# A change to a kernel

A Trainium2 kernel in raw Bass. Each change is traced through the code before it is run; then its result is given, and at the end why.

## The inputs

From the reference program:

~~~python
D_MODEL = 1024
BATCH = 1
SEQ = 1024
DEPTH = 1
CHUNK = 64
HEAD_DIM = 64
RMS_EPS = 1e-6
NEG_INF = -1e30
A_HEADS = 8
A_KV_HEADS = 2
A_GROUP = A_HEADS // A_KV_HEADS
A_WINDOW = 128
A_WIN_CHUNKS = A_WINDOW // CHUNK
A_WIDTH = A_HEADS * HEAD_DIM
B_HEADS = 4
B_VDIM = 2 * HEAD_DIM
B_WIDTH = B_HEADS * B_VDIM
B_QBLOCK = 128
MIX_WIDTH = A_WIDTH + B_WIDTH
A_Q_COLS = A_HEADS * HEAD_DIM
A_K_COLS = A_KV_HEADS * HEAD_DIM
A_V_COLS = A_KV_HEADS * HEAD_DIM
A_G_COLS = A_WIDTH
B_Q_COLS = B_HEADS * 2 * HEAD_DIM
B_K_COLS = B_HEADS * 2 * HEAD_DIM
B_V_COLS = B_WIDTH
B_G_COLS = B_WIDTH
IN_WIDTH = A_Q_COLS + A_K_COLS + A_V_COLS + A_G_COLS + B_Q_COLS + B_K_COLS + B_V_COLS + B_G_COLS
kernel_name = "hybrid_swa_sink_diffattn_alibi_sandwich"
_drawn_inputs = setup_inputs
def setup_inputs(seed: int = 0) -> dict:
    key = jax.random.key(seed)
    ks = jax.random.split(key, 12)
    f32 = jnp.float32
    return {
        "x": jax.random.normal(ks[0], (BATCH, SEQ, D_MODEL), f32),
        "w_in": jax.random.normal(ks[1], (DEPTH, D_MODEL, IN_WIDTH), f32) * D_MODEL ** -0.5,
        "w_out": jax.random.normal(ks[2], (DEPTH, MIX_WIDTH, D_MODEL), f32) * MIX_WIDTH ** -0.5,
        "pre_norm_g": 1.0 + 0.05 * jax.random.normal(ks[3], (DEPTH, D_MODEL), f32),
        "post_norm_g": 1.0 + 0.05 * jax.random.normal(ks[4], (DEPTH, D_MODEL), f32),
        "sinks": 0.5 * jax.random.normal(ks[5], (DEPTH, A_HEADS), f32),
        "lambda_q1": 0.1 * jax.random.normal(ks[6], (DEPTH, HEAD_DIM), f32),
        "lambda_k1": 0.1 * jax.random.normal(ks[7], (DEPTH, HEAD_DIM), f32),
        "lambda_q2": 0.1 * jax.random.normal(ks[8], (DEPTH, HEAD_DIM), f32),
        "lambda_k2": 0.1 * jax.random.normal(ks[9], (DEPTH, HEAD_DIM), f32),
        "subln_g": 1.0 + 0.05 * jax.random.normal(ks[10], (DEPTH, B_VDIM), f32),
    }
def setup_inputs(seed=0):
    import zlib
    import numpy as np
    out = dict(_drawn_inputs(seed))
    spreads = {}
    factors = {'sinks': 8.0, 'lambda_q1': 3.073, 'lambda_k2': 8.0}
    for name, (base, spread) in spreads.items():
        noise = np.random.default_rng([zlib.crc32(name.encode()), seed]).standard_normal(out[name].shape)
        drawn = base * np.exp(spread * noise) if base else spread * noise
        out[name] = __import__('jax').numpy.asarray(drawn.astype(out[name].dtype))
    for name, factor in factors.items():
        out[name] = (out[name] * factor).astype(out[name].dtype)
    return out
~~~

## The kernel

This version passes the check below. Parts that the changes do not touch are left out, as marked.

~~~python
import math
import concourse.bass as bass
from concourse import mybir
P = 128
SEQ, D_MODEL = 1024, 1024
CHUNK, HEAD_DIM = 64, 64
EPS = 1e-6
MASKED = -1e30
A_HEADS, A_KV = 8, 2
A_PAIRS = A_HEADS // A_KV
A_WIDTH = A_HEADS * HEAD_DIM
B_HEADS, B_WIDTH = 4, 512
TILES = SEQ // P
KT = D_MODEL // P
CHUNKS = SEQ // CHUNK
HALF = 512
LAMBDA_INIT = 0.8 - 0.6 * math.exp(-0.3 * 0)
SCALE = 1.0 / math.sqrt(HEAD_DIM)
# ... lines 19 to 26 left out
VG = V_WIDTH // 2
UNITS = [("qB", 0), ("kB", 0), ("qB", 1), ("kA", 0), ("kB", 1), ("qB", 2), ("qA", 0), ("kB", 2),
         ("qA", 1), ("qA", 2), ("qA", 3), ("qB", 3), ("kB", 3), ("gB", 0), ("gB", 1), ("gB", 2),
         ("gA", 0), ("gA", 1), ("gA", 2), ("gA", 3), ("gB", 3)]
NU = len(UNITS)
GATES = [n for n, (kind, _) in enumerate(UNITS) if kind in ("gA", "gB")]
PLAIN = [n for n, (kind, _) in enumerate(UNITS) if kind in ("qA", "kA")]
STACKED = [n for n, (kind, _) in enumerate(UNITS) if kind in ("qB", "kB")]
B_ORDER = [0, 2, 1, 3]
PASSES = 3
PIECES = 6
KP = KT * PASSES // PIECES
RAW, SPLIT = 2, 3
# ... lines 40 to 49 stand in the diff
                 + [4, 7, 7, 6, 3, 6, 5, 5] + [6, 1, 5])
# ... lines 51 to 57 stand in the diff
    return 2.0 ** (-8.0 * (h + 1) / B_HEADS)
def make_schedule():
    steps, later, held = [], [], []
    pieces = [(n, half, p) for n in range(NU) for half in range(2) for p in range(PIECES)]
    at = 0
    def take(count):
        nonlocal at
        for n, half, p in pieces[at:at + count]:
# ... lines 66 to 75 left out
        at = min(at + count, len(pieces))
# ... lines 77 to 83 left out
    order = [("b", u) for u in range(3 * TILES)] + [("a", c) for c in range(CHUNKS)]
    order += [("b", u) for u in range(3 * TILES, B_UNITS)]
    place = {unit: n for n, unit in enumerate(order)}
# ... lines 87 to 92 left out
    for slot in range(len(order) + 3):
        kind, now = order[slot] if slot < len(order) else (None, None)
        count = PIECES_BESIDE[slot]
        last = order[slot - 1] if 0 < slot <= len(order) else (None, None)
        if last[0] == "b":
            steps.append(("b_mix", last[1]))
        before = order[slot - 2] if 2 <= slot < len(order) + 2 else (None, 0)
# ... lines 100 to 105 left out
        first = [(f"{which}_transpose", unit, 0) if which == "b" else ("a_transpose", unit)
                 for which, unit in turning[:1]]
# ... lines 108 to 112 left out
        if slot in SCORES_FIRST:
            first.reverse()
        steps += first[:1]
        if slot in PIECE_BETWEEN and len(first) == 2:
# ... lines 117 to 120 left out
        for n, (which, unit) in enumerate(turning):
# ... lines 122 to 138 left out
            if which == "b" and unit % 4 == 3:
                steps.append(("b_square", unit // 4))
        if kind == "b" and not turning:
            steps.append(("b_exp", now))
        take(1)
        count -= 1
        vector_parts()
# ... lines 146 to 165 stand in the diff
                 lambda_q2, lambda_k2, subln_g, out):
    F32, F32R = mybir.dt.float32, mybir.dt.float32r
# ... lines 168 to 170 left out
    def place(name, at_kb, shape, dtype=F32):
        return nc.alloc_sbuf_tensor_at(name, shape, dtype, offset=base + int(at_kb * KB))
    hT_hi = place("hT_hi", 0, [P, KT, SEQ], F32R)
    hT_lo = place("hT_lo", 32, [P, KT, SEQ], F32R)
    w_raw = place("w_raw", 64, [P, RAW, KT, P])
# ... lines 176 to 190 left out
    out_B = place("out_B", 164.25, [P, B_HEADS, SEQ])
    qT_A = place("qT_A", 180.25, [P, 2, CHUNKS, 2, CHUNK])
# ... lines 193 to 196 left out
    gate = place("gate", 203.75, [P, HALF])
    junk = place("junk", 205.75, [P, P])
    small = place("small", 206.25, [P, 352])
    wv_raw = place("wv_raw", 120, [P, KT, V_WIDTH])
    x_in = place("x_in", 140, [P, XS, D_MODEL])
    wv_hi = place("wv_hi", 152, [P, KT, V_WIDTH], F32R)
# ... lines 203 to 214 stand in the diff
        assert taken[0] <= 352
        return small[:, taken[0] - width:taken[0]]
# ... lines 217 to 219 left out
    min_b = column(2 * B_UNITS)
    sum_b = column(2 * B_UNITS)
    inv_b = column(2 * B_UNITS)
    mix_b = column(B_UNITS)
    square_b = column(4)
    mean_b = column(4)
    rms_b = column(4)
# ... lines 227 to 235 left out
    neg_sink = column(A_PAIRS)
    neg_slope = column(A_PAIRS)
    q_scale = column(A_PAIRS)
    sub_g = column(1)
    out_g = column(1)
    lam_dot = column(2)
# ... lines 242 to 267 stand in the diff
    half_made = sem("half_made")
    consts_made = sem("consts_made")
# ... lines 270 to 284 left out
    w_hi_ready = sem("w_hi_ready")
    w_lo_ready = sem("w_lo_ready")
    projected = sem("projected")
# ... lines 288 to 291 left out
    gate_done = sem("gate_done")
    gated = sem("gated")
    b_scored = sem("b_scored")
    b_biased = sem("b_biased")
# ... lines 296 to 299 left out
    b_valued = sem("b_valued")
# ... lines 301 to 304 left out
    turned_full = sem("turned_full")
    turned_read = sem("turned_read")
    mixed_read = sem("mixed_read")
# ... lines 308 to 311 left out
    a_summed = sem("a_summed")
    a_inverted = sem("a_inverted")
# ... lines 314 to 320 stand in the diff
    y_squared = sem("y_squared")
    y_meaned = sem("y_meaned")
    y_rooted = sem("y_rooted")
    y_weighted = sem("y_weighted")
    y_added = sem("y_added")
    def x_turned_at(t):
        return scores[:, 1024 * (t % 2):1024 * (t % 2) + 1024].rearrange("p (k c) -> p k c", c=P)
    def by_chunk(tokens):
        return tokens.rearrange("p (c q) -> p c q", q=CHUNK)
    def a_half(j, half):
# ... lines 331 to 341 stand in the diff
        return t + 2 if t or part is None else part + 1
    def halves_done(kind, index, half):
        return 2 * UNITS.index((kind, index)) + half + 1
    def plain_count(kind, index, half):
        return 2 * PLAIN.index(UNITS.index((kind, index))) + half + 1
    def stack_count(n, half):
        parts = [2 if UNITS[m][0] == "qB" else 4 for m in STACKED]
        at = STACKED.index(n)
        return 2 * sum(parts[:at]) + parts[at] * (half + 1)
    turned_users = [s for s in SCHEDULE
# ... lines 352 to 354 left out
    mixed_users = [s for s in SCHEDULE if s[0] == "a_values" or s[0] == "b_values" and s[1] % 4 == 3]
    def mixed_before(step):
        at = SCHEDULE.index(step)
# ... lines 358 to 361 left out
    def gate_count(n, half):
        return 2 * GATES.index(n) + half + 1
    def proj_user(n, half):
        return 2 * TILES + 2 * n + half
    def wait_proj_free(engine, filling):
        before = filling - 2
# ... lines 368 to 372 left out
        n, half = divmod(before - 2 * TILES, 2)
        if n in GATES:
            engine.wait_ge(gate_done, gate_count(n, half))
        elif n in STACKED:
            engine.wait_ge(stack_lo, stack_count(n, half))
        else:
            engine.wait_ge(plain_stored, plain_count(*UNITS[n], half))
    w_cols = w_in[0].rearrange("(k p) e -> p k e", p=P)
    def unit_columns(n):
        kind, i = UNITS[n]
        if kind == "kA":
            return [(AK, P)]
        if kind in ("qA", "gA"):
# ... lines 386 to 404 stand in the diff
        def _(sp):
            def load_x(t):
                if t >= XS:
                    sp.wait_ge(x_turned, tile_count(t - XS))
                sp.dma_start(x_in[:, t % XS, :], x[0, t * P:(t + 1) * P, :]).then_inc(x_loaded[t % XS], 16)
            load_x(0)
            sp.dma_start(pre_g[:, :], pre_norm_g[0:1, :].to_broadcast([P, D_MODEL])).then_inc(pre_g_loaded, 16)
# ... lines 412 to 420 left out
            def load_small():
                sp.dma_start(sink_in, sinks[0:1, :].to_broadcast([P, A_HEADS])).then_inc(small_loaded, 16)
                sp.dma_start(sub_g, subln_g.rearrange("a e -> e a")).then_inc(small_loaded, 16)
                for v, vector in enumerate((lambda_q1, lambda_k1, lambda_q2, lambda_k2)):
                    sp.dma_start(lam_in[:, v, 0:HEAD_DIM],
                                 vector[0:1, :].to_broadcast([P, HEAD_DIM])).then_inc(small_loaded, 16)
            def load_w(n):
                if n >= RAW:
                    sp.wait_ge(w_hi_ready, n - RAW + 1)
                    sp.wait_ge(w_lo_ready, n - RAW + 1)
                to = 0
                for first, count in unit_columns(n):
# ... lines 433 to 452 stand in the diff
                    load_w(t - 5)
                if t == 5:
                    load_small()
            sp.wait_ge(pads_made, 1)
            sp.wait_ge(v_stored, 2 * TILES)
            a_cols = slice(B_WIDTH, V_WIDTH)
            sp.dma_start(v_shift[CHUNK:P, :, :], v_sb[0:CHUNK, :, a_cols]).then_inc(v_shifted, 16)
            sp.dma_start(v_shift[0:CHUNK, 1:TILES, :],
# ... lines 461 to 478 stand in the diff
                pool.wait_ge(w_hi_ready, n + 1)
                nc.gpsimd.tensor_tensor(w_lo[:, n % SPLIT], w_raw[:, n % RAW],
                                        w_hi[:, n % SPLIT].bitcast(F32), ALU.subtract).then_inc(w_lo_ready, 1)
            def root(out_, in_, width, done):
                nc.gpsimd.tensor_tensor(out_, in_, neg_half[:, 0:width], ALU.pow).then_inc(done, 1)
# ... lines 484 to 489 left out
            for t in range(TILES):
# ... lines 491 to 495 left out
                if t == 0:
                    pool.wait_ge(wv_hi_ready, 1)
                    k, cols = slice(0, 4), slice(0, VG)
                    nc.gpsimd.tensor_tensor(wv_lo[:, k, cols], wv_raw[:, k, cols], wv_hi[:, k, cols].bitcast(F32),
                                            ALU.subtract).then_inc(wv_lo_first, 1)
                if t == 2:
                    nc.gpsimd.iota(dist_b[:, :], [[-1, SEQ]], base=SEQ - P, channel_multiplier=1,
                                   allow_small_or_imprecise_dtypes=True).then_inc(dist_made, 1)
                    nc.gpsimd.iota(dist_a[:, 1, :], [[-1, P]], base=CHUNK, channel_multiplier=1,
                                   allow_small_or_imprecise_dtypes=True).then_inc(dist_made, 1)
                if t == TILES - 1:
                    for n in (0, 1):
                        low_weights(n)
# ... lines 509 to 519 stand in the diff
                    nc.gpsimd.tensor_scalar(mean_b, square_b, 1.0 / P, EPS, ALU.mult,
                                            ALU.add).then_inc(b_meaned, 1)
# ... lines 522 to 524 left out
                    root(rms_b, mean_b, 4, b_rooted)
                elif step == "a_weights":
                    c = i[0]
                    pool.wait_ge(a_inverted, c + 1)
# ... lines 529 to 538 stand in the diff
                act.wait_ge(wv_loaded[ready], 16)
                nc.scalar.activation(wv_hi[:, k, cols], wv_raw[:, k, cols], ACT.Copy).then_inc(wv_hi_ready, 1)
            def high_h(t, part=0):
                k = feature_parts(t)[part]
                act.wait_ge(x_turned, tile_count(t, part))
                nc.scalar.activation(hT_hi[:, k, t * P:(t + 1) * P], x_turned_at(t)[:, k],
                                     ACT.Copy).then_inc(h_hi_ready, 1)
# ... lines 546 to 582 left out
                    act.wait_ge(consts_made, 2)
                    nc.scalar.activation(lam_exp, lam_dot, ACT.Exp).then_inc(lam_exped, 1)
# ... lines 585 to 595 stand in the diff
                    source = proj[:, proj_user(n, half) % 2, :]
                    tokens = slice(HALF * half, HALF * half + HALF)
                    act.wait_ge(projected, 2 * n + half + 1)
                    if kind == "qB":
                        for m in range(2):
                            own = slice(HEAD_DIM * m, HEAD_DIM * (m + 1))
                            nc.scalar.activation(q_stack[head][m][own, tokens], source[own, :], ACT.Copy,
                                                 scale=SCALE / slope_b(head)).then_inc(stack_hi, 1)
# ... lines 604 to 661 left out
                elif step == "a_scores":
                    c = i[0]
                    s = 4 * (c % 2)
                    for j in range(A_PAIRS):
                        w = a_weights[:, c % 2, j, :]
                        act.wait_ge(a_biased, 4 * c + j + 1)
                        nc.scalar.activation(w, w, ACT.Exp, scale=-1.0, bias=min_a[:, s + j:s + j + 1],
                                             accum_out=sum_a[:, s + j:s + j + 1]).then_inc(a_exped, 1)
                    act.wait_ge(a_sinked, c + 1)
                    nc.scalar.activation(sink_w[:, s:s + 4], sink_arg[:, s:s + 4], ACT.Exp).then_inc(a_exped, 1)
                elif step == "a_transpose":
# ... lines 673 to 675 left out
                    else:
                        act.wait_ge(b_valued, 3 * TILES)
                    act.wait_ge(turned_full, turned_count("a_transpose", c))
# ... lines 679 to 709 stand in the diff
                if t == 0:
                    dve.wait_ge(pre_g_loaded, 16)
                dve.wait_ge(x_scaled, t + 1)
                for k in feature_parts(t):
                    cols = slice(P * k.start, P * k.stop)
                    nc.vector.scalar_tensor_tensor(x_in[:, t % XS, cols], x_in[:, t % XS, cols],
                                                   x_scale[:, t:t + 1], pre_g[:, cols], ALU.mult,
                                                   ALU.mult).then_inc(x_normed, 1)
            def low_h(t):
                tokens = slice(P * t, P * t + P)
# ... lines 720 to 779 left out
            for step, *i in SCHEDULE:
# ... lines 781 to 799 left out
                elif step == "gate":
# ... lines 801 to 803 left out
                    tokens = slice(HALF * half, HALF * half + HALF)
# ... lines 805 to 807 left out
                    nc.vector.scalar_tensor_tensor(gate[:, :], gate[:, :], 1.0, source,
                                                   ALU.add, ALU.mult).then_inc(gate_done, 1)
                    dve.wait_ge(gate_done, g + 1)
                    if kind == "gB":
                        dve.wait_ge(turned_read, turned_count("b_finish_transpose", 2 * head + half))
# ... lines 813 to 823 stand in the diff
                    dve.wait_ge(b_exped, 2 * u + 2)
                    pair = slice(2 * u, 2 * u + 2)
                    nc.vector.reciprocal(inv_b[:, pair], sum_b[:, pair]).then_inc(b_inverted, 1)
                    dve.wait_ge(b_inverted, u + 1)
                    nc.vector.tensor_scalar(mix_b[:, u:u + 1], sum_b[:, 2 * u:2 * u + 1],
                                            inv_b[:, 2 * u + 1:2 * u + 2], neg_lam, ALU.mult,
                                            ALU.mult).then_inc(b_ratio, 1)
                    dve.wait_ge(b_ratio, u + 1)
                    for first in range(0, keys, HALF):
                        part = slice(first, min(first + HALF, keys))
# ... lines 834 to 883 left out
                elif step == "a_weights":
# ... lines 885 to 887 left out
                    nc.vector.tensor_tensor(total_a[:, s:s + 4], sum_a[:, s:s + 4], sink_w[:, s:s + 4],
                                            ALU.add).then_inc(a_summed, 1)
                    dve.wait_ge(a_summed, c + 1)
                    nc.vector.reciprocal(inv_a[:, s:s + 4], total_a[:, s:s + 4]).then_inc(a_inverted, 1)
                elif step == "a_values":
                    c = i[0]
                    dve.wait_ge(a_valued, c + 1)
                    nc.vector.tensor_scalar(qT_A[:, :, c],
# ... lines 896 to 931 stand in the diff
                if t >= 2:
                    pe.wait_ge(h_lo_ready, tile_count(t - 2))
                for part, ks in enumerate(feature_parts(t)):
                    pe.wait_ge(x_normed, tile_count(t, part))
                    for k in range(ks.start, ks.stop):
                        at = 1024 * (t % 2) + P * k
                        last = nc.tensor.transpose(scores[:, at:at + P], x_in[:, t % XS, P * k:P * k + P],
# ... lines 939 to 978 left out
            for step, *i in SCHEDULE:
# ... lines 980 to 1058 left out
                elif step == "a_transpose":
# ... lines 1060 to 1062 left out
                    for j in range(A_PAIRS):
                        last = nc.tensor.transpose(turned[:, P * j:P * j + P], a_weights[:, c % 2, j, :],
                                                   ident[:, :])
                    last.then_inc(turned_full, 1)
                elif step == "a_values":
                    c = i[0]
                    pe.wait_ge(turned_read, turned_count("a_transpose", c))
                    pe.wait_ge(mixed_read, mixed_before((step, *i)))
                    for h in range(2):
                        part = slice(HEAD_DIM * h, HEAD_DIM * (h + 1))
                        v = v_sb[:, c // 2, B_WIDTH:V_WIDTH] if c % 2 else v_shift[:, c // 2, :]
# ... lines 1074 to 1096 stand in the diff
    import concourse.bacc as bacc
    import numpy as np
# ... lines 1099 to 1107 left out
~~~

## The check

Each version is built for the chip and then run in the instruction-level simulator with its race detector on. The run must end, and the outputs must be finite and agree with the reference within bounds. A version can fail by a data race, a semaphore race, a deadlock, NaN or inf, wrong values, a read of memory that it has not written, or a refusal by the build. The simulator fills memory that was never written with NaN and refuses most reads of bytes that still belong to an earlier tile.

## Change 1, to the kernel above

~~~diff
--- before.py
+++ after.py
@@ -40,10 +40,15 @@
 XS = 3
 WARM_UP = 24
 WV_AT = 5
-Y_PARTS = 3
-WO_RAW = 4
-OLDEST = NU % SPLIT
 FIRST_PIECES = 24
+PAIRS = TILES // 2
+HALF_K = KT // 2
+PRODUCTS = 7
+P1, P2, P6, P7, P5, P3, P4 = range(PRODUCTS)
+Y_ORIGINALS = {P1: (0, 0), P2: (1, 0), P4: (1, 1)}
+SUM_S1, SUM_S2, SUM_S3, SUM_S4 = range(1, 5)
+DIF_T1, DIF_T2, DIF_T4, DIF_T3 = range(1, 5)
+OUT_SLOTS = 3
 B_UNITS = B_HEADS * TILES
 PIECES_BESIDE = ([9, 4, 3, 4, 4, 5, 3, 7] + [5, 5, 2, 3, 6, 5, 2, 8] + [5, 5, 3, 4, 3, 5, 3, 6]
                  + [5, 3, 3, 1, 1, 4, 3, 4, 3, 2, 2, 4, 3, 2, 3, 2]
@@ -51,7 +56,7 @@
 SCORES_FIRST = {1, 2, 3, 10, 11, 17, 18, 45}
 PIECE_BETWEEN = {16, 27, 31, 44, 45}
 A_BEFORE = 1
-OUT_EVERY = 2
+WO_HIGH_AT = 30
 def slope_a(h):
     return 2.0 ** (-8.0 * (h + 1) / A_HEADS)
 def slope_b(h):
@@ -146,20 +151,20 @@
         if finishing:
             steps.append(("b_finish_transpose", before[1] // 4))
         take(max(0, count))
-    last = (NU - 1) * 2 * PIECES
-    outs = list(range(KT))
     while at < len(pieces):
         take(1)
         vector_parts()
-        if outs and at % OUT_EVERY == 0:
-            steps.append(("split_out", outs.pop(0)))
-        if at == last + PIECES + 1:
-            steps += [("y_split", 0), ("y_split", 1)]
-    steps += [("split_out", k) for k in outs]
-    for t in range(TILES):
-        if t + 2 < TILES:
-            steps.append(("y_split", t + 2))
-        steps += [("out_project", t, 0), ("out_project", t, 1), ("post", t)]
+        if len(pieces) - at == WO_HIGH_AT:
+            steps.append(("wo_split", P1))
+        if len(pieces) - at == PIECES + 1:
+            steps.append(("y_split", P1))
+    steps += [("y_split", P2), ("wo_split", P2), ("wo_sums",)]
+    steps += [("out_product", P1), ("y_sum", SUM_S1), ("y_sum", SUM_S2), ("y_split", P6), ("wo_split", P6)]
+    steps += [("out_product", P2), ("y_sum", SUM_S3), ("y_split", P7), ("wo_split", P7)]
+    steps += [("out_product", P6), ("y_sum", SUM_S4), ("y_split", P5), ("wo_split", P5)]
+    steps += [("out_product", P7), ("y_split", P3), ("wo_split", P3)]
+    steps += [("out_product", P5), ("y_split", P4), ("wo_split", P4)]
+    steps += [("out_product", P3), ("out_product", P4)]
     return steps
 SCHEDULE = make_schedule()
 def hybrid_layer(nc, x, w_in, w_out, pre_norm_g, post_norm_g, sinks, lambda_q1, lambda_k1,
@@ -203,12 +208,20 @@
     wv_lo = place("wv_lo", 172, [P, KT, V_WIDTH], F32R)
     pre_g = place("pre_g", 201.75, [P, D_MODEL])
     lam_in = place("lam_in", 118, [P, 4, HEAD_DIM])
-    wo_hi = place("wo_hi", 96, [P, KT, D_MODEL], F32R)
-    wo_lo = place("wo_lo", 128, [P, KT, D_MODEL], F32R)
-    wo_early = place("wo_early", 72, [P, 2 * SPLIT, D_MODEL])
-    post_g = place("post_g", 201.75, [P, D_MODEL])
-    x_res = place("x_res", 76, [P, 2, D_MODEL])
-    y_out = place("y_out", 88, [P, 2, D_MODEL])
+    wo_raw = place("wo_raw", 96, [P, KT, D_MODEL])
+    out_slots = [128, 0, 32]
+    wo_hi = [place(f"wo_hi{i}", at, [P, HALF_K, HALF], F32R) for i, at in enumerate(out_slots)]
+    wo_lo = [place(f"wo_lo{i}", at + 8, [P, HALF_K, HALF], F32R) for i, at in enumerate(out_slots)]
+    y_hi = [place(f"y_hi{i}", at + 16, [P, HALF_K, HALF], F32R) for i, at in enumerate(out_slots)]
+    y_lo = [place(f"y_lo{i}", at + 24, [P, HALF_K, HALF], F32R) for i, at in enumerate(out_slots)]
+    s1 = place("s1", 64, [P, HALF_K, HALF])
+    s2 = place("s2", 72, [P, HALF_K, HALF])
+    t2 = place("t2", 80, [P, HALF_K, HALF])
+    c12 = place("c12", 80, [P, PAIRS, HALF])
+    c11 = place("c11", 88, [P, PAIRS, HALF])
+    c22_parts = [place("c22_low", 180.25, [P, 2, HALF]), place("c22_high", 188.25, [P, 2, HALF])]
+    post_g = place("post_g", 160.25, [P, D_MODEL])
+    x_res = [place(f"x_res{t}", (64 if t < PAIRS else 96) + 4 * (t % PAIRS), [P, D_MODEL]) for t in range(TILES)]
     taken = [0]
     def column(width):
         taken[0] += width
@@ -242,26 +255,28 @@
     lam_exp = column(2)
     lam_dif = column(1)
     neg_lam = column(1)
-    y_square = square_b
-    y_mean = mean_b
-    y_scale = rms_b
+    y_square = sum_b[:, 0:2 * TILES]
+    y_mean = sum_b[:, 2 * TILES:3 * TILES]
+    y_scale = sum_b[:, 3 * TILES:4 * TILES]
     scores = nc.alloc_psum_tensor("scores", [P, 2048], F32)
     proj = nc.alloc_psum_tensor("proj", [P, 2, HALF], F32)
     banks = nc.alloc_psum_tensor("banks", [P, 1024], F32)
     turned = banks[:, 0:512]
     mixed = banks[:, 512:1024]
+    out_x = [scores[:, HALF * r:HALF * r + HALF] for r in range(PAIRS)]
+    out_y = [turned, mixed, proj[:, 0, :], proj[:, 1, :]]
     def sem(name):
         return nc.alloc_semaphore(name)
     x_loaded = [sem(f"x_loaded{i}") for i in range(XS)]
     wv_loaded = [sem(f"wv_loaded{i}") for i in range(4)]
     w_loaded = [sem(f"w_loaded{i}") for i in range(RAW)]
-    wo_loaded = [sem(f"wo_loaded{i}") for i in range(WO_RAW)]
+    wo_loaded = [sem("wo_loaded0"), sem("wo_loaded1")]
     pre_g_loaded = sem("pre_g_loaded")
     post_g_loaded = sem("post_g_loaded")
     small_loaded = sem("small_loaded")
     v_shifted = sem("v_shifted")
-    res_loaded = [sem("res_loaded0"), sem("res_loaded1")]
-    stored = [sem("stored0"), sem("stored1")]
+    res_loaded = [sem(f"res_loaded{t}") for t in range(TILES)]
+    stored = sem("stored")
     ident_made = sem("ident_made")
     dist_made = sem("dist_made")
     pads_made = sem("pads_made")
@@ -314,7 +329,11 @@
     a_weighted = sem("a_weighted")
     a_valued = sem("a_valued")
     wo_hi_ready = sem("wo_hi_ready")
-    wo_lo_ready = [sem("wo_lo_ready0"), sem("wo_lo_ready1")]
+    wo_lo_ready = sem("wo_lo_ready")
+    wo_summed = sem("wo_summed")
+    y_summed = sem("y_summed")
+    u_copied = sem("u_copied")
+    c_added = sem("c_added")
     y_hi_ready = sem("y_hi_ready")
     y_lo_ready = sem("y_lo_ready")
     out_projected = sem("out_projected")
@@ -331,11 +350,50 @@
         return qT_A[:, j // 2, half * CHUNKS // 2:(half + 1) * CHUNKS // 2, j % 2, :]
     def a_scores_at(c, j):
         return 1024 * (c % 2) + 512 * (j // 2) + P * (j % 2)
-    def y_parts(t, to):
-        tokens = slice(P * t, P * t + P)
-        a_parts = [(to[:, 2 * r:2 * r + 2, tokens].rearrange("p s (c q) -> p s c q", q=CHUNK),
-                    qT_A[:, r, 2 * t:2 * t + 2].rearrange("p c s q -> p s c q")) for r in range(2)]
-        return a_parts + [(to[:, A_PAIRS:KT, tokens], out_B[:, :, tokens])]
+    def heads_a(half, r):
+        return qT_A[:, r, CHUNKS // 2 * half:CHUNKS // 2 * (half + 1)].rearrange("p c s q -> p s c q")
+    def heads_b(half, r):
+        tokens = out_B[:, 2 * r:2 * r + 2, HALF * half:HALF * half + HALF]
+        return tokens.rearrange("p s (c q) -> p s c q", q=CHUNK)
+    def half_rows(to, r):
+        return to[:, 2 * r:2 * r + 2, :].rearrange("p s (c q) -> p s c q", q=CHUNK)
+    def y_operand(i, r):
+        if i in Y_ORIGINALS:
+            side, half = Y_ORIGINALS[i]
+            return heads_b(half, r) if side else heads_a(half, r)
+        if i == P7:
+            return heads_a(1, r)
+        return half_rows(s1 if i == P5 else s2, r)
+    def wo_part(rows, cols):
+        return wo_raw[:, HALF_K * rows:HALF_K * (rows + 1), HALF * cols:HALF * cols + HALF]
+    def wo_operand(i):
+        if i == P6:
+            return t2[:, :, :]
+        return wo_part(*{P1: (0, 0), P2: (1, 0), P7: (0, 1), P5: (0, 0), P3: (1, 1), P4: (1, 0)}[i])
+    def c22(r):
+        return c22_parts[r // 2][:, r % 2, :]
+    def c_half(t, half):
+        r = t % PAIRS
+        if t < PAIRS:
+            return (c12 if half else c11)[:, r, :]
+        return c22(r) if half else out_x[r]
+    def products_done(i, r):
+        return PAIRS * i + r + 1
+    def y_sums_before(i):
+        return {P6: SUM_S2, P7: SUM_S3, P5: SUM_S1, P3: SUM_S4}.get(i, 0)
+    def wo_sums_before(i):
+        return {P6: DIF_T2, P7: DIF_T3, P5: DIF_T1, P4: DIF_T4}.get(i, 0)
+    def wait_slot_free(engine, i):
+        if i >= OUT_SLOTS:
+            engine.wait_ge(out_projected, products_done(i - OUT_SLOTS, PAIRS - 1))
+        elif i:
+            engine.wait_ge(projected, 2 * NU)
+        else:
+            engine.wait_ge(b_valued, B_UNITS)
+    square_order = [(t, 0) for t in range(PAIRS)] + [(t + PAIRS, 1) for t in range(PAIRS)]
+    square_order += [(t, 1) for t in range(PAIRS)] + [(t + PAIRS, 0) for t in range(PAIRS)]
+    def squares_done(t, half):
+        return square_order.index((t, half)) + 1
     def feature_parts(t):
         return [slice(0, KT // 2), slice(KT // 2, KT)] if t == 0 else [slice(0, KT)]
     def tile_count(t, part=None):
@@ -386,19 +444,8 @@
             first = (AQ if kind == "qA" else AG) + HEAD_DIM * i
             return [(first, HEAD_DIM), (first + A_PAIRS * HEAD_DIM, HEAD_DIM)]
         return [({"qB": BQ, "kB": BK, "gB": BG}[kind] + P * i, P)]
-    def out_rows(k):
-        if k < A_PAIRS:
-            return [(HEAD_DIM * k, HEAD_DIM), (HEAD_DIM * (k + A_PAIRS), HEAD_DIM)]
-        return [(A_WIDTH + P * B_ORDER[k - A_PAIRS], P)]
     def load_count(n):
         return sum(16 * len(unit_columns(m)) for m in range(n % RAW, n + 1, RAW))
-    def wo_load_count(k):
-        return sum(16 * len(out_rows(m)) for m in range(k % WO_RAW, k + 1, WO_RAW))
-    def wo_raw(k):
-        slot = k % WO_RAW
-        if slot < 2:
-            return wo_early[:, OLDEST + SPLIT * slot, :]
-        return w_raw[:, slot - 2].rearrange("p k c -> p (k c)")
     v_runs = [[(BV, VG, 0)], [(BV + VG, B_WIDTH - VG, VG), (AV, P, B_WIDTH)]]
     with nc.Block() as block:
         @block.sync
@@ -433,20 +480,6 @@
                     sp.dma_start(w_raw[:, n % RAW, :, to:to + count],
                                  w_cols[:, :, first:first + count]).then_inc(w_loaded[n % RAW], 16)
                     to += count
-            def load_wo(k):
-                if k < 2:
-                    sp.wait_ge(projected, 2 * (NU - SPLIT) + 2)
-                elif k < WO_RAW:
-                    sp.wait_ge(w_hi_ready, NU)
-                    sp.wait_ge(w_lo_ready, NU)
-                else:
-                    sp.wait_ge(wo_hi_ready, k - WO_RAW + 1)
-                    sp.wait_ge(wo_lo_ready[k % 2], (k - WO_RAW) // 2 + 1)
-                to = 0
-                for first, count in out_rows(k):
-                    sp.dma_start(wo_raw(k)[to:to + count, :],
-                                 w_out[0, first:first + count, :]).then_inc(wo_loaded[k % WO_RAW], 16)
-                    to += count
             for t in range(5, TILES):
                 load_x(t)
                 if t < 7:
@@ -461,18 +494,23 @@
                          v_sb[CHUNK:P, 0:TILES - 1, a_cols]).then_inc(v_shifted, 16)
             for n in range(2, NU):
                 load_w(n)
-            for k in range(KT):
-                load_wo(k)
-            sp.wait_ge(projected, 2 * NU)
-            sp.wait_ge(gated, 2 * len(GATES))
+            sp.wait_ge(b_valued, B_UNITS)
+            for side in range(2):
+                rows = w_out[0, A_PAIRS * HEAD_DIM * side:A_PAIRS * HEAD_DIM * (side + 1), :]
+                sp.dma_start(wo_raw[HEAD_DIM * side:HEAD_DIM * (side + 1), 0:HALF_K, :],
+                             rows.rearrange("(k p) d -> p k d", p=HEAD_DIM)).then_inc(wo_loaded[0], 16)
+            for k, head in enumerate(B_ORDER):
+                sp.dma_start(wo_raw[:, HALF_K + k, :],
+                             w_out[0, A_WIDTH + P * head:A_WIDTH + P * head + P, :]).then_inc(wo_loaded[1], 16)
             sp.dma_start(post_g[:, :],
                          post_norm_g[0:1, :].to_broadcast([P, D_MODEL])).then_inc(post_g_loaded, 16)
             for t in range(TILES):
-                if t >= 2:
-                    sp.wait_ge(y_added, 2 * t - 2)
-                sp.dma_start(x_res[:, t % 2, :], x[0, t * P:(t + 1) * P, :]).then_inc(res_loaded[t % 2], 16)
-            for t in range(2):
-                sp.wait_ge(stored[t], 16 * 2 * (TILES // 2))
+                if t == 0:
+                    sp.wait_ge(y_lo_ready, 2 * (P3 + 1))
+                if t == PAIRS:
+                    sp.wait_ge(wo_lo_ready, PRODUCTS)
+                sp.dma_start(x_res[t][:, :], x[0, t * P:(t + 1) * P, :]).then_inc(res_loaded[t], 16)
+            sp.wait_ge(stored, 16 * 2 * TILES)
         @block.gpsimd
         def _(pool):
             def low_weights(n):
@@ -509,11 +547,28 @@
             for step, *i in SCHEDULE:
                 if step == "split" and i[0] >= 2:
                     low_weights(i[0])
-                elif step == "split_out" and i[0] % 2 == 0:
-                    k = i[0]
-                    pool.wait_ge(wo_hi_ready, k + 1)
-                    nc.gpsimd.tensor_tensor(wo_lo[:, k, :], wo_raw(k), wo_hi[:, k, :].bitcast(F32),
-                                            ALU.subtract).then_inc(wo_lo_ready[0], 1)
+                elif step == "wo_sums":
+                    pool.wait_ge(wo_loaded[1], 64)
+                    pool.wait_ge(wo_lo_ready, P1 + 1)
+                    nc.gpsimd.tensor_tensor(wo_part(0, 0), wo_part(0, 1), wo_part(0, 0),
+                                            ALU.subtract).then_inc(wo_summed, 1)
+                    pool.wait_ge(w_lo_ready, NU)
+                    pool.wait_ge(projected, 2 * NU)
+                    pool.wait_ge(wo_summed, DIF_T1)
+                    nc.gpsimd.tensor_tensor(t2[:, :, :], wo_part(1, 1), wo_part(0, 0),
+                                            ALU.subtract).then_inc(wo_summed, 1)
+                    pool.wait_ge(wo_summed, DIF_T2)
+                    pool.wait_ge(wo_lo_ready, P2 + 1)
+                    nc.gpsimd.tensor_tensor(wo_part(1, 0), wo_part(1, 0), t2[:, :, :],
+                                            ALU.subtract).then_inc(wo_summed, 1)
+                    nc.gpsimd.tensor_tensor(wo_part(0, 1), wo_part(1, 1), wo_part(0, 1),
+                                            ALU.subtract).then_inc(wo_summed, 1)
+                elif step == "wo_split" and i[0] > P2:
+                    n = i[0]
+                    pool.wait_ge(wo_hi_ready, n + 1)
+                    nc.gpsimd.tensor_tensor(wo_lo[n % OUT_SLOTS][:, :, :], wo_operand(n),
+                                            wo_hi[n % OUT_SLOTS][:, :, :].bitcast(F32),
+                                            ALU.subtract).then_inc(wo_lo_ready, 1)
                 elif step == "b_square":
                     f = i[0]
                     pool.wait_ge(b_squared, 4 * f + 4)
@@ -529,10 +584,10 @@
                     w = a_weights[:, c % 2]
                     r = inv_a[:, 4 * (c % 2):4 * (c % 2) + 4].unsqueeze(2).to_broadcast([P, A_PAIRS, P])
                     nc.gpsimd.tensor_tensor(w, w, r, ALU.mult).then_inc(a_weighted, 1)
-                elif step == "post":
-                    t = i[0]
-                    pool.wait_ge(y_meaned, t + 1)
-                    root(y_scale[:, t % 2:t % 2 + 1], y_mean[:, t % 2:t % 2 + 1], 1, y_rooted)
+                elif step == "out_product" and i[0] == P4:
+                    for t in range(TILES):
+                        pool.wait_ge(y_meaned, t + 1)
+                        root(y_scale[:, t:t + 1], y_mean[:, t:t + 1], 1, y_rooted)
         @block.scalar
         def _(act):
             def high_wv(k, cols, ready):
@@ -585,11 +640,16 @@
             for step, *i in SCHEDULE:
                 if step == "split" and i[0] >= 2:
                     high_weights(i[0])
-                elif step == "split_out":
-                    k = i[0]
-                    act.wait_ge(wo_loaded[k % WO_RAW], wo_load_count(k))
-                    act.wait_ge(turned_full, len(turned_users))
-                    nc.scalar.activation(wo_hi[:, k, :], wo_raw(k), ACT.Copy).then_inc(wo_hi_ready, 1)
+                elif step == "wo_split":
+                    n = i[0]
+                    act.wait_ge(wo_loaded[0], 32)
+                    if n == P2:
+                        act.wait_ge(wo_loaded[1], 64)
+                    if wo_sums_before(n):
+                        act.wait_ge(wo_summed, wo_sums_before(n))
+                    wait_slot_free(act, n)
+                    nc.scalar.activation(wo_hi[n % OUT_SLOTS][:, :, :], wo_operand(n),
+                                         ACT.Copy).then_inc(wo_hi_ready, 1)
                 elif step == "store":
                     n, half = i
                     kind, head = UNITS[n]
@@ -679,31 +739,56 @@
                     nc.scalar.activation(a_weightsT[:, :, :], turned[:, :].rearrange("p (j q) -> p j q", q=P),
                                          ACT.Copy).then_inc(turned_read, 1)
                 elif step == "y_split":
-                    t = i[0]
-                    tokens = slice(P * t, P * t + P)
-                    half = t // 4
-                    act.wait_ge(projected, 2 * NU - 1 + half)
-                    act.wait_ge(gated, 2 * len(GATES) - 1 + half)
-                    for to, part in y_parts(t, hT_hi):
-                        nc.scalar.activation(to, part, ACT.Copy).then_inc(y_hi_ready, 1)
-                elif step == "out_project":
-                    t, half = i
-                    act.wait_ge(out_projected, 2 * t + half + 1)
-                    if t >= 2:
-                        act.wait_ge(y_meaned, t - 1)
-                    if 2 * t + half:
-                        act.wait_ge(y_squared, 2 * t + half)
-                    at = 1024 * (t % 2) + HALF * half
-                    s = 2 * (t % 2) + half
-                    nc.scalar.activation(turned, scores[:, at:at + HALF], ACT.Square, scale=D_MODEL ** -0.5,
-                                         accum_out=y_square[:, s:s + 1]).then_inc(y_squared, 1)
-                elif step == "post":
-                    t = i[0]
-                    for half in range(2):
-                        act.wait_ge(y_added, 2 * t + half + 1)
-                        cols = slice(HALF * half, HALF * half + HALF)
-                        act.dma_start(out[0, P * t:P * t + P, cols],
-                                      y_out[:, t % 2, cols]).then_inc(stored[t % 2], 16)
+                    n = i[0]
+                    wait_slot_free(act, n)
+                    if n in Y_ORIGINALS:
+                        side, half = Y_ORIGINALS[n]
+                        act.wait_ge(gated, gate_count(GATES[-1 if side else -2], half))
+                    else:
+                        act.wait_ge(y_summed, 2 * y_sums_before(n))
+                    for r in range(2):
+                        nc.scalar.activation(half_rows(y_hi[n % OUT_SLOTS], r), y_operand(n, r),
+                                             ACT.Copy).then_inc(y_hi_ready, 1)
+                elif step == "out_product":
+                    n = i[0]
+                    if n in (P1, P6, P7):
+                        if n == P1:
+                            act.wait_ge(projected, 2 * NU)
+                        if n == P6:
+                            act.wait_ge(wo_summed, DIF_T4)
+                            act.wait_ge(wo_lo_ready, P6 + 1)
+                        if n == P7:
+                            act.wait_ge(y_summed, 2 * SUM_S3)
+                        for r in range(PAIRS):
+                            act.wait_ge(out_projected, products_done(n, r))
+                            to = {P1: c11[:, r, :], P6: c12[:, r, :], P7: c22(r)}[n]
+                            nc.scalar.activation(to, out_x[r], ACT.Copy).then_inc(u_copied, 1)
+                    elif n in (P5, P3, P4):
+                        if n == P4:
+                            order = square_order[2 * PAIRS:]
+                        else:
+                            order = square_order[PAIRS * (n == P3):PAIRS * (n == P3) + PAIRS]
+                        for t, half in order:
+                            r = t % PAIRS
+                            if t >= PAIRS and half == 0:
+                                act.wait_ge(out_projected, products_done(P4, r))
+                            else:
+                                act.wait_ge(c_added, PAIRS * {P5: 0, P3: 1, P4: 2}[n] + r + 1)
+                            at = squares_done(t, half)
+                            if at > 1:
+                                act.wait_ge(y_squared, at - 1)
+                            else:
+                                act.wait_ge(gated, 2 * len(GATES))
+                            nc.scalar.activation(gate[:, :], c_half(t, half), ACT.Square, scale=D_MODEL ** -0.5,
+                                                 accum_out=y_square[:, 2 * t + half:2 * t + half + 1]
+                                                 ).then_inc(y_squared, 1)
+                    if n == P4:
+                        for t in range(TILES):
+                            for half in range(2):
+                                act.wait_ge(y_added, 2 * t + half + 1)
+                                cols = slice(HALF * half, HALF * half + HALF)
+                                act.dma_start(out[0, P * t:P * t + P, cols],
+                                              x_res[t][:, cols]).then_inc(stored, 16)
         @block.vector
         def _(dve):
             def norm_x(t):
@@ -813,11 +898,12 @@
                     else:
                         dve.wait_ge(mixed_read, mixed_users.index(("a_values", CHUNKS - 1)) + 1)
                     nc.vector.tensor_tensor(o, by_chunk(gate[:, :]), o, ALU.mult).then_inc(gated, 1)
-                elif step == "split_out" and i[0] % 2 == 1:
-                    k = i[0]
-                    dve.wait_ge(wo_hi_ready, k + 1)
-                    nc.vector.tensor_tensor(wo_lo[:, k, :], wo_raw(k), wo_hi[:, k, :].bitcast(F32),
-                                            ALU.subtract).then_inc(wo_lo_ready[1], 1)
+                elif step == "wo_split" and i[0] <= P2:
+                    n = i[0]
+                    dve.wait_ge(wo_hi_ready, n + 1)
+                    nc.vector.tensor_tensor(wo_lo[n % OUT_SLOTS][:, :, :], wo_operand(n),
+                                            wo_hi[n % OUT_SLOTS][:, :, :].bitcast(F32),
+                                            ALU.subtract).then_inc(wo_lo_ready, 1)
                 elif step == "b_mix":
                     u = i[0]
                     keys = P * (u % TILES + 1)
@@ -896,36 +982,67 @@
                                             mixed[:, 0:A_PAIRS * CHUNK].rearrange("p (r s q) -> p r s q", s=2, q=CHUNK),
                                             0.5, None, ALU.mult).then_inc(mixed_read, 1)
                 elif step == "y_split":
-                    t = i[0]
-                    tokens = slice(P * t, P * t + P)
-                    for p, ((to, part), (high, _)) in enumerate(zip(y_parts(t, hT_lo), y_parts(t, hT_hi))):
-                        dve.wait_ge(y_hi_ready, Y_PARTS * t + p + 1)
-                        nc.vector.tensor_tensor(to, part, high.bitcast(F32), ALU.subtract).then_inc(y_lo_ready, 1)
-                elif step == "post":
-                    t = i[0]
-                    if t == 0:
+                    n = i[0]
+                    for r in range(2):
+                        dve.wait_ge(y_hi_ready, 2 * n + r + 1)
+                        nc.vector.tensor_tensor(half_rows(y_lo[n % OUT_SLOTS], r), y_operand(n, r),
+                                                half_rows(y_hi[n % OUT_SLOTS], r).bitcast(F32),
+                                                ALU.subtract).then_inc(y_lo_ready, 1)
+                elif step == "y_sum":
+                    which = i[0]
+                    if which == SUM_S1:
+                        dve.wait_ge(gated, 2 * len(GATES))
+                        dve.wait_ge(projected, 2 * NU)
+                        dve.wait_ge(w_lo_ready, NU)
+                    elif which == SUM_S4:
+                        dve.wait_ge(y_lo_ready, 2 * (P6 + 1))
+                    for r in range(2):
+                        if which == SUM_S1:
+                            nc.vector.tensor_tensor(half_rows(s1, r), heads_a(1, r), heads_b(1, r),
+                                                    ALU.add).then_inc(y_summed, 1)
+                        elif which == SUM_S2:
+                            dve.wait_ge(y_summed, 2 * (SUM_S1 - 1) + r + 1)
+                            nc.vector.tensor_tensor(half_rows(s2, r), half_rows(s1, r), heads_a(0, r),
+                                                    ALU.subtract).then_inc(y_summed, 1)
+                        elif which == SUM_S3:
+                            nc.vector.tensor_tensor(heads_a(1, r), heads_a(0, r), heads_a(1, r),
+                                                    ALU.subtract).then_inc(y_summed, 1)
+                        else:
+                            nc.vector.tensor_tensor(half_rows(s2, r), heads_b(0, r), half_rows(s2, r),
+                                                    ALU.subtract).then_inc(y_summed, 1)
+                elif step == "out_product":
+                    n = i[0]
+                    if n in (P2, P5, P3):
+                        for r in range(PAIRS):
+                            dve.wait_ge(out_projected, products_done(n, r))
+                            dve.wait_ge(u_copied, PAIRS * {P2: 0, P5: 2, P3: 1}[n] + r + 1)
+                            c = {P2: c11[:, r, :], P5: c22(r), P3: c12[:, r, :]}[n]
+                            nc.vector.tensor_tensor(c, out_y[r], c, ALU.add).then_inc(c_added, 1)
+                    elif n == P4:
                         dve.wait_ge(post_g_loaded, 16)
-                    if t >= 2:
-                        dve.wait_ge(stored[t % 2], 32 * (t // 2))
-                    s = 2 * (t % 2)
-                    for half in range(2):
-                        cols = slice(HALF * half, HALF * half + HALF)
-                        at = 1024 * (t % 2) + HALF * half
-                        dve.wait_ge(y_squared, 2 * t + half + 1)
-                        if half:
-                            nc.vector.scalar_tensor_tensor(
-                                y_mean[:, t % 2:t % 2 + 1], y_square[:, s:s + 1], EPS, y_square[:, s + 1:s + 2],
-                                ALU.add, ALU.add).then_inc(y_meaned, 1)
-                        nc.vector.tensor_tensor(y_out[:, t % 2, cols], scores[:, at:at + HALF], post_g[:, cols],
-                                                ALU.mult).then_inc(y_weighted, 1)
-                    dve.wait_ge(y_weighted, 2 * t + 2)
-                    dve.wait_ge(res_loaded[t % 2], 16 * (t // 2 + 1))
-                    dve.wait_ge(y_rooted, t + 1)
-                    for half in range(2):
-                        cols = slice(HALF * half, HALF * half + HALF)
-                        nc.vector.scalar_tensor_tensor(y_out[:, t % 2, cols], y_out[:, t % 2, cols],
-                                                       y_scale[:, t % 2:t % 2 + 1], x_res[:, t % 2, cols],
-                                                       ALU.mult, ALU.add).then_inc(y_added, 1)
+                        low, high = slice(0, HALF), slice(HALF, D_MODEL)
+                        for t in range(TILES):
+                            early, late = ((0, low), (1, high)) if t < PAIRS else ((1, high), (0, low))
+                            for half, cols in (early, late):
+                                dve.wait_ge(y_squared, squares_done(t, half))
+                                if half == late[0]:
+                                    nc.vector.scalar_tensor_tensor(
+                                        y_mean[:, t:t + 1], y_square[:, 2 * t:2 * t + 1], EPS,
+                                        y_square[:, 2 * t + 1:2 * t + 2], ALU.add, ALU.add).then_inc(y_meaned, 1)
+                                c = c_half(t, half)
+                                weighted = c11[:, t % PAIRS, :] if t >= PAIRS and half == 0 else c
+                                if t >= PAIRS and half == 0:
+                                    dve.wait_ge(y_added, 2 * (t - PAIRS) + 2)
+                                nc.vector.tensor_tensor(weighted, c, post_g[:, cols],
+                                                        ALU.mult).then_inc(y_weighted, 1)
+                            dve.wait_ge(y_weighted, 2 * t + 2)
+                            dve.wait_ge(res_loaded[t], 16)
+                            dve.wait_ge(y_rooted, t + 1)
+                            for half, cols in ((0, low), (1, high)):
+                                c = c11[:, t % PAIRS, :] if t >= PAIRS and half == 0 else c_half(t, half)
+                                nc.vector.scalar_tensor_tensor(x_res[t][:, cols], c, y_scale[:, t:t + 1],
+                                                               x_res[t][:, cols], ALU.mult,
+                                                               ALU.add).then_inc(y_added, 1)
         @block.tensor
         def _(pe):
             def turn_x(t):
@@ -1074,23 +1191,39 @@
                         last = nc.tensor.matmul(mixed[part, 0:A_PAIRS * CHUNK], v[:, part],
                                                 a_weightsT[:, 2 * h:2 * h + 2, :], start=True, stop=True)
                     last.then_inc(a_valued, 1)
-                elif step == "out_project":
-                    t, half = i
-                    tokens, cols = slice(P * t, P * t + P), slice(HALF * half, HALF * half + HALF)
-                    pe.wait_ge(y_lo_ready, Y_PARTS * (t + 1))
-                    if t >= 2:
-                        pe.wait_ge(y_weighted, 2 * (t - 2) + half + 1)
-                    at = 1024 * (t % 2) + HALF * half
-                    for p, (y, w) in enumerate(((hT_hi, wo_hi), (hT_lo, wo_hi), (hT_hi, wo_lo))):
-                        for k in range(KT):
-                            if t == 0 and half == 0 and p != 1:
-                                if p:
-                                    pe.wait_ge(wo_lo_ready[k % 2], k // 2 + 1)
-                                else:
-                                    pe.wait_ge(wo_hi_ready, k + 1)
-                            last = nc.tensor.matmul(scores[:, at:at + HALF], y[:, k, tokens], w[:, k, cols],
-                                                    start=(p == 0 and k == 0), stop=(p == PASSES - 1 and k == KT - 1))
-                    last.then_inc(out_projected, 1)
+                elif step == "out_product":
+                    n = i[0]
+                    slot = n % OUT_SLOTS
+                    for r in range(PAIRS):
+                        if n == P2:
+                            if r == 0:
+                                pe.wait_ge(turned_read, len(turned_users))
+                                pe.wait_ge(mixed_read, len(mixed_users))
+                            if r == 2:
+                                pe.wait_ge(gate_done, 2 * len(GATES))
+                        elif n == P5:
+                            pe.wait_ge(c_added, r + 1)
+                        elif n == P3:
+                            pe.wait_ge(c_added, PAIRS + r + 1)
+                        elif n in (P6, P7, P4):
+                            pe.wait_ge(u_copied, PAIRS * {P6: 0, P7: 1, P4: 2}[n] + r + 1)
+                        elif r == 0:
+                            pe.wait_ge(b_biased, 2 * B_UNITS)
+                        to = out_x[r] if n in (P1, P6, P7, P4) else out_y[r]
+                        starts = n in (P1, P2, P5)
+                        for p, (y, w) in enumerate(((y_hi, wo_hi), (y_lo, wo_hi), (y_hi, wo_lo))):
+                            if r == 0 and p == 0:
+                                pe.wait_ge(wo_hi_ready, n + 1)
+                            if r == 0 and p == 2:
+                                pe.wait_ge(wo_lo_ready, n + 1)
+                            for k in range(HALF_K):
+                                if r == 0 and p < 2 and k % 2 == 0:
+                                    pe.wait_ge(y_lo_ready if p else y_hi_ready, 2 * n + k // 2 + 1)
+                                last = nc.tensor.matmul(to, y[slot][:, k, P * r:P * r + P], w[slot][:, k, :],
+                                                        start=(starts and p == 0 and k == 0),
+                                                        stop=(p == PASSES - 1 and k == HALF_K - 1),
+                                                        skip_group_check=True)
+                        last.then_inc(out_projected, 1)
 INPUTS = ["x", "w_in", "w_out", "pre_norm_g", "post_norm_g", "sinks", "lambda_q1", "lambda_k1",
           "lambda_q2", "lambda_k2", "subln_g"]
 def kernel(**inputs):
~~~

### Trace

**1. Hunks in order.**
- Constants: `Y_PARTS`, `WO_RAW`, `OLDEST` go; seven-product constants, `OUT_SLOTS = 3` and `WO_HIGH_AT = 30` come in. `PIECES_BESIDE` is context only.
- Schedule tail: `split_out`, `out_project`, `post` are replaced by `wo_split`, `y_split`, `wo_sums`, `y_sum`, `out_product`.
- Placement: `wo_raw` 96–128 KB, three 32 KB slots at 128, 0, 32; `s1` 64, `s2` 72, `t2`/`c12` 80, `c11` 88, `c22` inside `qT_A`, `post_g` 160.25, `x_res` over 64–80 and 96–112.
- PSUM: `out_x` is the four `scores` banks; `out_y` is `turned`, `mixed`, both `proj` banks. Semaphores are changed to match.
- Helpers for operands, slot waits and counts.
- SP: new `w_out`, `post_g` and `x_res` loads.
- Pool: `wo_sums`, low parts of `wo` after P2, the roots.
- ACT: high parts, PSUM copies, squares, stores.
- DVE: low parts of P1 and P2, `y_sum`, `c_added`, the finish.
- PE: seven products of 4 rows, 3 passes, 4 k.

**2. Algebra.** Let A11, A12 be heads_a, heads_b of token half 0, and A21, A22 those of half 1. S1 = A21+A22, S2 = S1−A11, S3 = A11−A21, S4 = A12−S2. On the weights T1 = B12−B11, T2 = B22−T1, T3 = B22−B12, and the third sum is B21−T2, the negative of the usual T4. `out_x` runs P1, +P6, +P7, +P4, so its end is C21 with the right sign. `c11` = P1+P2. `c22` = U3+P5. `c12` = U2 plus a bank holding P5+P3. The algebra closes.

**3. PSUM accumulation.** `starts = n in (P1, P2, P5)`. Each `out_x[r]` is 512 fp32, one bank. Per the Trainium skill's PSUM page, a matmul without the first flag adds where the bit is set, and reads by ACT or DVE leave the bits alone. P6 on row r waits `u_copied` r+1, P7 4+r+1, P4 8+r+1; P5 waits `c_added` r+1 and P3 waits 4+r+1. The bank handoffs close.

**4. Overlays.** Is `s1` over live `w_raw`? S1 waits `projected` 42 and `w_lo_ready` 21, so no. Is `c12` over live `t2`? The P6 copy waits `wo_summed` 3 and `wo_lo_ready` 3. Is `c22` over live heads_a(0)? The P7 copy waits `y_summed` 6, after S3. `x_res[0]` waits `y_lo_ready` 12, after the last `s2` reader. These close, provided every counted increment is actually issued in the order assumed. What else lives in 96–164 KB is left out, so the SP wait on `b_valued` 32 cannot be fully checked.

**5. One semaphore, two engines.** `wo_lo_ready` comes from DVE (P1, P2) and Pool (the rest). Can Pool's P6 increment precede DVE's P2? Pool first passes `wo_lo_ready` P2+1 = 2 inside `wo_sums`, so no, again if both DVE steps exist.

**6. Does the schedule contain every step?** Five of the products have `wo_split` in the straight-line tail along with P2's. P1's is conditional: `if len(pieces) - at == WO_HIGH_AT: steps.append(("wo_split", P1))`, inside `while at < len(pieces)` and after `take(1)`. It is emitted only if the loop is entered with at least 31 pieces left.

`pieces` has 21 × 2 × 6 = 252 entries. Slot by slot, `PIECES_BESIDE` sums as 39 + 36 + 34 = 109 for the 24 b slots, 45 for the 16 a slots, 43 for the last 8 b slots, and 12 for the final three: 209.

**7. Were pieces taken before slot 0?** The line that uses `FIRST_PIECES = 24` is left out. The passing code bounds it instead. Head 0 needs units 0 and 1, pieces 0–23, but slot 0 has only 9. Head 2 starts at slot 16 and needs `("kB", 2)`, which is unit 7, so 96 pieces; the slots before it give only 75, and 75 + 24 = 99 fits. Head 1 at slot 8 needs 60: 39 + 24 = 63. The a slots need unit 10, 132 pieces: 109 + 24 = 133. So the 24 are taken up front.

Could the slots take fewer than their counts? The printed `take(1)` is paired with `count -= 1`, and the slot ends with `take(max(0, count))`. Extra takes only raise `at`. Some lines between are left out, but the margins of 3, 3 and 1 leave little room for fewer.

The loop is therefore entered with `at` about 233, 19 left. After the first `take(1)` at most 18 are left. The test for 30 is never true. The test for `PIECES + 1` = 7 is met, so `y_split` P1 is emitted.

**8. Following the missing step.** ACT's first `wo_split` is P2. It writes `wo_hi[1]` and makes `wo_hi_ready` 1. ACT's next scheduled work is `out_product` P1, where it waits `out_projected` ≥ `products_done(0, 0)` = 1. It reaches no later `wo_split` until that passes.

DVE's `wo_split` P2 waits `wo_hi_ready` ≥ 2. The value is 1, and the next increment would be ACT's P6, behind the wait above. DVE stops with `wo_lo_ready` at 0.

Pool's `wo_sums` waits `wo_lo_ready` ≥ 1 and stops.

PE's P1 waits `wo_hi_ready` ≥ 1, which P2's copy meets. It runs passes 0 and 1 on `wo_hi[0]`, which no step wrote under that name, then at p = 2 waits `wo_lo_ready` ≥ 1. The row never reaches `last.then_inc(out_projected, 1)`.

The cycle is PE on DVE, DVE on ACT, ACT on PE. No engine outside it increments any of these three semaphores.

**9. Does another failure come before the hang?** `wo_hi[0]` covers 128–136 KB, inside `wv_raw` (120–140 KB), so those bytes have been written and are not fresh NaN. No other step writes them after `b_valued`, so the stray read meets no concurrent writer. Its product stays in PSUM, because ACT never copies an unfinished row.

**10. Remaining places.** In the `w_out` loads, heads 0–3 land on partitions 0–63 and heads 4–7 on 64–127, waited for at 32; the B rows are waited for at 64. Pool touches only SBUF operands, legal by the PSUM page. `square_order` agrees with the `c_added` counts.

**11. Weighing.** Overlays, algebra and bank handoffs hold on the printed lines. The fault met first is the unreachable trigger at 30 remaining pieces, which drops P1's weight split and closes a wait cycle on every schedule. The uncertainty is the left-out scheduler lines, bounded by step 7. The forecast is a deadlock at the first output product.

Verdict before the run: it deadlocks (chance of passing: 10 in 100).

### Result

The version read memory that it had not written, or went out of bounds.

~~~text
RuntimeError: Attempt to read data for sbuf tensor wo_hi0_87 (id: 44) accessed memory that's potentially conflicting with
  - k_stack_56 (line 177, 
~~~

## Trying a fix

Steps 6 to 8 found the missing `("wo_split", P1)`: about 19 pieces remain, so 30 is never met. `wo_hi0` is `wo_hi[0]`, read by PE's P1 unwritten, with bytes still belonging to `k_stack`; the printed message breaks off there. The trigger must fall inside the tail loop.

~~~diff
--- before.py
+++ after.py
@@ -57,5 +57,5 @@
 PIECE_BETWEEN = {16, 27, 31, 44, 45}
 A_BEFORE = 1
-WO_HIGH_AT = 30
+WO_HIGH_AT = 12
 def slope_a(h):
     return 2.0 ** (-8.0 * (h + 1) / A_HEADS)
~~~

The tail loop takes single pieces from about 19 remaining, so 12 is reached once, before `y_split` P1 at 7. ACT then writes `wo_hi[0]`, DVE `wo_lo[0]`, and all counts gain the missing increment. Splits through unit 18 should precede it, so SP can reach the `w_out` loads. The left-out tiles around 96 to 164 KB remain the main risk, since the first fault may have hidden an overlay race; a pass is still the likelier outcome. Chance of passing: 80 in 100.

The patched version passed the check.

The pass confirms that moving the trigger to 12 schedules P1's weight split and that no overlay race followed; it does not prove the exact piece count at entry, which rests on left-out scheduler lines, as the forecast's "about 19" does. The patched version was not run on a chip. The patch cures the fault. It keeps all seven products, and gives up only the earlier place that 30 asked for, which the loop could not reach.

## Why change 1 failed

The deciding rules are the check's refusal of bytes that still belong to an earlier tile and, from the code, that a count does not say which step raised it. P2's copy raised `wo_hi_ready` to 1 and so met PE's wait for P1, `pe.wait_ge(wo_hi_ready, n + 1)`. Before the change `split_out` took its indices from a list, and `steps += [("split_out", k) for k in outs]` emitted whatever the loop had left, so none could be lost.

A chip would be harmed: by the code, stale bytes enter the product, and then PE, DVE and ACT wait on each other (not run).

The trace in hindsight. The conclusion of steps 6 and 7, that the test for 30 is never true, agrees with the run, and step 8 followed the missing step and found the stray read. One sentence of step 8 is false: "No engine outside it increments any of these three semaphores". Pool also increments `wo_lo_ready`, for the products after P2, as step 5 says; the cycle stands because Pool is stopped in `wo_sums`. Step 9 went wrong in stopping at "those bytes have been written and are not fresh NaN". It tested only NaN and a concurrent writer, and passed over the check's other printed rule, refusal of "bytes that still belong to an earlier tile".

Step 9's sentence "No other step writes them after `b_valued`" is also false: P7 and P4 use slot 0 too, and their `wo_split` writes `wo_hi[0]`. The stray read still meets no writer, because ACT reaches those splits only after `out_product` P1, where it is stopped.

The order was already in step 8. PE's wait on `wo_hi_ready` is met and its first matmul issues before p = 2, where the wait on `wo_lo_ready` would close the cycle. So the refused read comes first and the deadlock second. Step 11's "fault met first" named the right fault with its later symptom.

The deadlock has the same cause, and the patched version does not have it: with P1's split emitted, DVE raises `wo_lo_ready` and the waits move on.

To carry over. When a schedule step is emitted on an exact remaining count, check that the first test sees that count or more and that no later step skips over it; here one piece is taken before each test. If the step is missing, look for a wait that another step's increment satisfies, and test the read behind it against tile ownership before forecasting a hang.
